# A change to a kernel

A Trainium2 kernel in raw Bass. Each change is traced through the code before it is run; then its result is given, and at the end why.

## The inputs

From the reference program:

~~~python
D_MODEL = 1024
BATCH = 1
SEQ = 256
DEPTH = 2
PLE_DIM = 256
ROPE_THETA = 500000.0
NORM_EPS = 1e-6
Q_BLOCK = 128
DA_HEADS = 4
DA_DQK = 64
DA_DV = 2 * DA_DQK
DA_ROT = DA_DQK // 4
SSD_HEADS = 8
SSD_HEADDIM = 64
SSD_DINNER = SSD_HEADS * SSD_HEADDIM
SSD_GROUPS = 2
SSD_DSTATE = 128
SSD_CONV = 4
SSD_CHUNK = 128
SSD_CONV_DIM = SSD_DINNER + 2 * SSD_GROUPS * SSD_DSTATE
GLA_HEADS = 4
GLA_DK = 64
GLA_DV = 128
GLA_GATE_RANK = 16
GLA_GATE_NORMALIZER = 16.0
GLA_CHUNK = 64
DA_WIDTH = DA_HEADS * DA_DV
GLA_WIDTH = GLA_HEADS * GLA_DV
MIX_WIDTH = DA_WIDTH + SSD_DINNER + GLA_WIDTH
D_FF = -(-8 * D_MODEL // (3 * 256)) * 256
IN_SIZES = (
    DA_HEADS * 2 * DA_DQK,
    DA_HEADS * 2 * DA_DQK,
    DA_WIDTH,
    SSD_DINNER,
    SSD_CONV_DIM,
    SSD_HEADS,
    GLA_HEADS * GLA_DK,
    GLA_HEADS * GLA_DK,
    GLA_WIDTH,
    GLA_WIDTH,
    GLA_GATE_RANK,
)
IN_COLS = sum(IN_SIZES)
IN_SPLITS = tuple(int(v) for v in np.cumsum(IN_SIZES)[:-1])
DEPTH_2 = 1
def setup_inputs(seed=0):
    out = dict(first_inputs(seed))
    for name, value in second_inputs(seed + 1).items():
        if name != "x":
            out[name + "_2"] = value
    return out
def setup_inputs(seed=0):
    import zlib
    import numpy as np
    out = dict(_drawn_inputs(seed))
    spreads = {}
    factors = {'da_q_norm': 3.383,
     'da_k_norm': 4.221,
     'da_lambda_q1': 2.843,
     'da_sub_norm': 3.709,
     'ssd_norm': 2.718,
     'gla_b_gate': 5.251,
     'gla_norm': 3.696,
     'norm1_g_2': 3.499,
     'hg_lower_bounds_2': 3.283,
     'hg_norm_g_2': 5.91,
     'conv_b_2': 3.985,
     'lru_b_r_2': 8.0,
     'lru_b_i_2': 7.051,
     'norm2_g_2': 3.295,
     'b_group_2': 4.441,
     'b_router_2': 5.323,
     'final_g_2': 2.818}
    for name, (base, spread) in spreads.items():
        noise = np.random.default_rng([zlib.crc32(name.encode()), seed]).standard_normal(out[name].shape)
        drawn = base * np.exp(spread * noise) if base else spread * noise
        out[name] = __import__('jax').numpy.asarray(drawn.astype(out[name].dtype))
    for name, factor in factors.items():
        out[name] = (out[name] * factor).astype(out[name].dtype)
    return out
~~~

## The kernel

This version passes the check below. Parts that the changes do not touch are left out, as marked.

~~~python
import math
from contextlib import ExitStack
import concourse.bass as bass
from concourse import mybir
import numpy as np
F32 = mybir.dt.float32
I32 = mybir.dt.int32
ACT = mybir.ActivationFunctionType
ALU = mybir.AluOpType
AX = mybir.AxisListType
P = 128
D = 1024
KD = D // P
SEQ = 256
NT = SEQ // P
DEPTH = 2
EPS = 1e-6
SLOT = 4096
NB = 3
NPS = 8
# ... lines 21 to 29 left out
NM = 16
# ... lines 31 to 33 left out
NG, EPG = 4, 8
NE = NG * EPG
DE = 512
KE = DE // P
SL = 64
PAIRS = NE // 2
NXS = 8
# ... lines 41 to 51 left out
def unit_tiles(first, last):
    return [(("unit", u), 1) for u in range(first, last + 1)]
SECOND_TILES = (
    [("m1", 4), ("hf", 4), ("hq", 2)]
    + [tile for i in range(4) for tile in ((("lx", i), 2), (("lev", i), 2))]
# ... lines 57 to 63 stand in the diff
    for name, count in [("cp", 2)]:
        first[name] = n
# ... lines 66 to 74 left out
        first[name] = n
        n += count
    return first, n
TILE, N_TILES = number_tiles()
ROWS1 = 58
CP1 = dict(an=0, fn=8, cw=16, cb=48, gb=56)
CP2 = dict(n1=0, lb=8, cw=16, cb=48, br=56, bi=64, lam=72)
# ... lines 82 to 89 stand in the diff
    w = d["w_in"][layer].rearrange("(k p) n -> p k n", p=P)
    T = lambda name: TILE[name, layer]
# ... lines 92 to 143 left out
def program(nc, d, out):
    LOADS = first_loads(d, 0) + first_loads(d, 1) + second_loads(d)
# ... lines 146 to 152 left out
    N_LOADS = len(LOADS)
# ... lines 154 to 157 left out
    with ExitStack() as ctx:
        def sb(name, shape, dt=F32):
            return ctx.enter_context(nc.sbuf_tensor(name, shape, dt))
        sems = {}
        def sem(name):
            if name not in sems:
                sems[name] = ctx.enter_context(nc.semaphore(name))
            return sems[name]
        ring = sb("weights", [P, NB, SLOT])
        h = sb("h", [P, NT, D])
        hmeta = sb("h_meta", [P, D])
# ... lines 169 to 175 stand in the diff
        cp2 = sb("cp2", [P, 80])
        gw2 = sb("gw2", [GLA_RANK, DEPTH, 256])
        wrt = sb("wrt", [P, KD, NG + NE])
        ident = sb("ident", [P, P])
        tri = sb("tri", [P, P])
        tri64 = sb("tri64", [P, P])
        ones = sb("ones", [P, P])
# ... lines 183 to 193 left out
        passes = sb("passes", [P, 1], I32)
        place_i = sb("place_i", [P, SL], I32)
# ... lines 196 to 198 left out
        st2 = sb("st2", [P, 64])
        mhalf = sb("mhalf", [P, 64])
        s8 = sb("s8", [P, 32, 32])
        arena = sb("arena", [P, 22400])
        psum = [ctx.enter_context(nc.psum_tensor(f"bank{i}", [P, 512], F32)) for i in range(NPS)]
# ... lines 204 to 206 left out
            def take(self, *shape):
                n = int(np.prod(shape))
                v = arena[:, self.at:self.at + n]
                self.at += n
                assert self.at <= 22400, self.at
                if len(shape) == 2:
                    v = v.rearrange("p (a b) -> p a b", a=shape[0])
                elif len(shape) == 3:
                    v = v.rearrange("p (a b c) -> p a b c", a=shape[0], b=shape[1])
                elif len(shape) == 4:
                    v = v.rearrange("p (a b c e) -> p a b c e", a=shape[0], b=shape[1], c=shape[2])
                return v
# ... lines 219 to 241 left out
        mflat = mix[:, :, :].rearrange("p a b -> p (a b)")
# ... lines 243 to 268 left out
        S = c.take(2, HG_H, P)
# ... lines 270 to 285 left out
        mTt = mflat[:, 1024:3072].rearrange("p (a b) -> p a b", a=KD)
# ... lines 287 to 289 left out
        c = Carve(4 * SLOT)
        yE = c.take(D)
# ... lines 292 to 298 stand in the diff
        hidT = mflat[:, 1152:1664].rearrange("p (k n) -> p k n", k=KE)
        xsE = mflat[:, 1664:2688].rearrange("p (k n) -> p k n", k=KD)
# ... lines 301 to 306 stand in the diff
        def bc1v(layer, name):
            o, n = BC1[name]
            return bc[:, layer * NBC1 + o:layer * NBC1 + o + n]
        def bc2v(name):
            o, n = BC2[name]
            return bc[:, o:o + n]
        def slot(ch, k, n, off=0):
# ... lines 314 to 317 left out
            def next(self, name, by=1):
                self.seen[name] = self.seen.get(name, 0) + by
                return self.seen[name]
        def psum_full(tile):
            return sem(f"psum_full{tile % NPS}")
        def psum_free(tile):
            return sem(f"psum_free{tile % NPS}")
        def fills(tile):
            return tile // NPS + 1
# ... lines 327 to 339 left out
        def _(sp):
            sp.dma_start(h[:, :, :], d["x"][0].rearrange("(t p) n -> p t n", p=P)).then_inc(sem("x_loaded"), 16)
            for ch, (parts, _) in enumerate(LOADS):
                if ch >= NB:
                    kind, at = freed[ch - NB]
# ... lines 345 to 348 left out
                for off, k, nn, src, *part in parts:
                    dst = slot(ch, k, nn, off)
                    if part:
                        dst = dst[:, :, part[0][0]:part[0][1]]
# ... lines 353 to 370 left out
            def ring_free(q):
                kind, at = freed[N_LOADS - NB + q]
# ... lines 373 to 391 left out
            for k in range(KE):
                for e in range(2):
                    i = 6 * PAIRS - 2 + e
                    sp.dma_start(expert_slot[i % NXS][:, D * k:D * k + D], wsrc[4 + e][NE - 2 + e][:, D * k:D * k + D]).then_inc(sem(f"last_down{k}"), 16)
            sp.wait_ge(sem("passes_ready"), 1)
            n_passes = sp.value_load(passes[0:1, 0:1], min_val=1, max_val=MAX_PASSES)
            with sp.If(n_passes > 1):
                with sp.Fori(1, n_passes) as turn:
                    with sp.Fori(0, PAIRS) as i:
                        n = turn * PAIRS + i
                        for c6 in range(6):
                            if c6 % 2 == 0:
# ... lines 404 to 410 stand in the diff
        def _(g):
            n = Counts()
            g.memset(ident[:, :], 0.0).then_inc(sem("g_zero"), 1)
            g.memset(ones[:, :], 1.0).then_inc(sem("g_zero"), 1)
# ... lines 415 to 437 left out
                g.tensor_tensor(st2[:, at:at + cols], st1[:, at:at + cols], mhalf[:, 0:cols], ALU.pow).then_inc(sem("power_done"), 1)
# ... lines 439 to 442 left out
            for layer in range(DEPTH):
# ... lines 444 to 456 left out
                if layer == DEPTH - 1:
                    rsqrt(1, 2)
# ... lines 459 to 465 stand in the diff
                if layer == 0:
                    layer_rows(g, 1, "bc1_loaded")
                    g.dma_start(hmeta[0:NM, :], d["meta_tokens_2"]).then_inc(sem("route_weights_loaded"), 16)
                    g.dma_start(wrt[:, :, 0:NG], d["w_group_2"][0].rearrange("(p k) n -> p k n", p=P),
                                allow_slow_non_contiguous=True).then_inc(sem("route_weights_loaded"), 16)
                    for q in range(NG):
                        g.dma_start(wrt[:, :, NG + EPG * q:NG + EPG * q + EPG], d["w_router_2"][0, q].rearrange("(p k) n -> p k n", p=P),
                                    allow_slow_non_contiguous=True).then_inc(sem("route_weights_loaded"), 16)
# ... lines 474 to 480 left out
        def _(pe):
            n = Counts()
            mm = nc.tensor.matmul
            def claim(tile):
                if tile >= NPS:
                    pe.wait_ge(psum_free(tile - NPS), fills(tile - NPS))
                return psum[tile % NPS]
# ... lines 488 to 505 left out
            def transposes(tile, src, cols, q=P):
                b = claim(tile)
                for j, at in enumerate(cols):
                    ins = nc.tensor.transpose(b[:, q * j:q * j + q], src[0:q, at:at + P], ident[0:q, 0:q])
                ins.then_inc(psum_full(tile), 1)
            def turn(tile, src, t, ready):
                pe.wait_ge(sem(ready), n.next(ready))
                for half in range(2):
                    transposes(tile + 2 * t + half, src[:, t, :], [512 * half + P * j for j in range(4)])
# ... lines 515 to 517 left out
            def rows_out(tile, ch, k_chunks, lhs, apart, first_rows=None, lhs_tile=None, ahead={}):
                banks = [claim(tile + i) for i in range(4)]
                last = k_chunks - 1
                order = [(k, (0, 1)) for k in range(k_chunks - apart)]
                order += [(k, (t,)) for t in range(NT) for k in range(k_chunks - apart, k_chunks)]
                for k, turns in order:
                    c_ = ch + k // 4
                    if k % 4 == 0 and 0 in turns:
                        pe.wait_ge(chunk_full(c_), full_at[c_])
                    if lhs_tile is not None and 0 in turns and k >= k_chunks - NPS:
                        pe.wait_ge(psum_free(lhs_tile + k), fills(lhs_tile + k))
                    if k in ahead and 0 in turns:
                        ahead[k]()
                    if first_rows is not None and turns == (1,) and k == last:
                        first_rows()
                    w = slot(c_, min(4, k_chunks - (k - k % 4)), D)
                    for t in turns:
                        for half in range(2):
                            i = 2 * t + half
                            ins = mm(banks[i][:, :], lhs(k, t), w[:, k % 4, 512 * half:512 * half + 512], start=(k == 0), stop=(k == last))
                            if k == last:
                                ins.then_inc(psum_full(tile + i), 1)
                    if k % 4 == 3 and k != last and 1 in turns:
                        ins.then_inc(sem("chunks_used"), 1)
                return ch + (k_chunks + 3) // 4
# ... lines 543 to 909 left out
            for m in range(KD):
# ... lines 911 to 914 left out
                if m % 2:
                    ins.then_inc(psum_full(TILE["ub"] + m // 2), 1)
# ... lines 917 to 942 stand in the diff
                pe.wait_ge(sem("pick_ready"), n + 1)
                if before is not None:
                    pe.wait_ge(sem("y_ready"), before)
                for q in range(2):
                    for c4 in range(4):
                        for t in range(NT):
                            ins = mm(psum[2 + q][:, P * c4:P * c4 + P], xn[:, t, 512 * q + P * c4:512 * q + P * c4 + P], pick[:, t, :],
                                     start=(t == 0), stop=(t == NT - 1))
                    ins.then_inc(sem("xs_full"), 1)
            def landed(n, c6):
                if isinstance(n, int):
                    at, times = (6 * n + c6) % NXS, (6 * n + c6) // NXS + 1
                    if n < PAIRS - 1 or c6 < 4:
                        pe.wait_ge(sem(f"expert_chunk{at}"), 16 * times)
                else:
                    at = c6
                    before = 6 * PAIRS // NXS
                    pe.wait_ge(sem(f"expert_chunk{at}"), n * 16 + 16 * (1 + before - PAIRS))
                return expert_slot[at]
# ... lines 962 to 967 stand in the diff
                return ins
            def sum_up(n, first, turns=range(NT)):
                pe.wait_ge(sem("y_ready"), n * 2 + 2)
                pe.wait_ge(sem("pickT_ready"), n + 1)
                for t in turns:
                    for half in range(2):
                        ins = mm(psum[4 + 2 * t + half][:, :], pickT[:, P * t:P * t + P], yE[:, 512 * half:512 * half + 512],
                                 start=first, stop=True, skip_group_check=True)
                return ins
# ... lines 977 to 983 stand in the diff
                expand(n, 0, 0).then_inc(sem("gate_full"), 1)
# ... lines 985 to 999 left out
                    pe.wait_ge(sem("xs_ready"), n * 2 + 4)
# ... lines 1001 to 1013 left out
                else:
                    for half in range(2):
# ... lines 1016 to 1022 stand in the diff
                    pe.wait_ge(sem("passes_ready"), 1)
                    n_passes = pe.value_load(passes[0:1, 0:1], min_val=1, max_val=MAX_PASSES)
# ... lines 1025 to 1031 left out
        def _(act):
            n = Counts()
            def copy(dst, tile, src, func=ACT.Copy, **kw):
                act.wait_ge(psum_full(tile), fills(tile))
                act.activation(dst, src, func, **kw).then_inc(psum_free(tile), 1)
# ... lines 1037 to 1162 left out
            def copy_unit(u):
                dst, func = ((ly, ACT.Copy), (ga, ACT.Sigmoid), (gb, ACT.Sigmoid))[u // 4]
# ... lines 1165 to 1197 left out
            act.activation(ra, ra, ACT.Exp).then_inc(sem("a_ready"), 1)
            copy_unit(4)
            act.wait_ge(sem("sq_ready"), n.next("sq_ready"))
# ... lines 1201 to 1209 stand in the diff
                    act.wait_ge(sem("hid_ready"), n)
                act.activation(silE, psum[0][:, :], ACT.Silu).then_inc(sem("sil_ready"), 1)
            for i in range(PAIRS):
                pair(i, True)
            act.wait_ge(sem("passes_ready"), 1)
# ... lines 1215 to 1220 left out
        def _(v):
            n = Counts()
            TT, TS, STT = nc.vector.tensor_tensor, nc.vector.tensor_scalar, nc.vector.scalar_tensor_tensor
            def bank(tile):
                return psum[tile % NPS]
            def rsqrt(cols, width):
                TS(st1[:, 0:cols], st1[:, 0:cols], 1.0 / width, EPS, ALU.mult, ALU.add).then_inc(sem("power_asked"), 1)
                v.wait_ge(sem("power_done"), n.next("power_done"))
            def sum_squares(t):
                nc.vector.tensor_tensor_reduce(out=xn[:, t, :], in0=h[:, t, :], in1=h[:, t, :], scale=1.0, scalar=0.0,
                                               op0=ALU.mult, op1=ALU.add, accum_out=st1[:, t:t + 1]).then_inc(sem("dve_step"), 1)
                v.wait_ge(sem("dve_step"), n.next("dve_step"))
                TS(st1[:, t:t + 1], st1[:, t:t + 1], 1.0 / D, EPS, ALU.mult, ALU.add).then_inc(sem("power_asked"), 1)
            def scaled(t):
                v.wait_ge(sem("power_done"), n.next("power_done"))
                TS(xn[:, t, :], h[:, t, :], st2[:, t:t + 1], None, ALU.mult).then_inc(sem("xn_ready"), 1)
            def scaled_rows(t, gain_row, dst, k):
                v.wait_ge(sem("power_done"), n.next("power_done"))
                STT(dst, h[:, t, :].rearrange("p (j k) -> p j k", k=k), st2[:, t:t + 1], gain_row.rearrange("p (j k) -> p j k", k=k),
                    ALU.mult, ALU.mult).then_inc(sem("xn_ready"), 1)
            def norm_evac(tile, t, gain):
                for half in range(2):
                    k = tile + 2 * t + half
                    v.wait_ge(psum_full(k), fills(k))
                    src = bank(k)[:, :].rearrange("p (j t) -> p j t", j=4)
                    dst = xT[:, 4 * half:4 * half + 4, NM + P * t:NM + P * t + P]
                    if gain is None:
                        nc.vector.tensor_copy(dst, src).then_inc(psum_free(k), 1)
                    else:
                        TT(dst, src, gain[:, 4 * half:4 * half + 4].unsqueeze(2).to_broadcast([P, 4, P]), ALU.mult).then_inc(psum_free(k), 1)
            def add_rows(tile, t):
                for half in range(2):
                    k = tile + 2 * t + half
                    dst = h[:, t, 512 * half:512 * half + 512]
# ... lines 1255 to 1263 left out
                    TT(s_, s_, ppv[:, t, o:o + 512], ALU.mult).then_inc(sem("dve_step"), 1)
                    v.wait_ge(sem("dve_step"), n.next("dve_step"))
                    TT(h[:, t, o:o + 512], h[:, t, o:o + 512], s_, ALU.add).then_inc(sem("dve_step"), 1)
                    v.wait_ge(sem("dve_step"), n.next("dve_step"))
# ... lines 1268 to 1272 left out
            for layer in range(DEPTH):
# ... lines 1274 to 1296 left out
                    nc.vector.tensor_copy(posf[:, :], pos[:, :]).then_inc(sem("dve_step"), 1)
                    v.wait_ge(sem("dve_step"), n.next("dve_step"))
                    TT(ang[:, :, :], posf[:, :].unsqueeze(2).to_broadcast([P, NT, 8]), frq[:, :].unsqueeze(1).to_broadcast([P, NT, 8]), ALU.mult).then_inc(sem("dve_step"), 1)
                    v.wait_ge(sem("dve_step"), n.next("dve_step"))
                    TS(angk[:, :, :], ang[:, :, :], 1.0 / (2 * math.pi), None, ALU.mult).then_inc(sem("dve_step"), 1)
                    v.wait_ge(sem("dve_step"), n.next("dve_step"))
                    TS(angk[:, :, :], angk[:, :, :], 12582912.0, None, ALU.add).then_inc(sem("dve_step"), 1)
                    v.wait_ge(sem("dve_step"), n.next("dve_step"))
                    TS(angk[:, :, :], angk[:, :, :], 12582912.0, None, ALU.subtract).then_inc(sem("dve_step"), 1)
                    v.wait_ge(sem("dve_step"), n.next("dve_step"))
                    for part in (6.28125, 0.0019350051879882812, 3.0199158e-07):
                        STT(ang[:, :, :], angk[:, :, :], -part, ang[:, :, :], ALU.mult, ALU.add).then_inc(sem("dve_step"), 1)
                        v.wait_ge(sem("dve_step"), n.next("dve_step"))
# ... lines 1310 to 1314 left out
                    TT(xn[:, t, :], tm[:, t, 0:1024], tm[:, t, 0:1024], ALU.mult).then_inc(sem("dve_step"), 1)
                    v.wait_ge(sem("dve_step"), n.next("dve_step"))
                    nc.vector.reduce_sum(st1[:, 16 * t:16 * t + 16], xn[:, t, :].rearrange("p (h d) -> p h d", d=DQK), axis=AX.X).then_inc(sem("dve_step"), 1)
                    v.wait_ge(sem("dve_step"), n.next("dve_step"))
                    TS(st1[:, 16 * t:16 * t + 16], st1[:, 16 * t:16 * t + 16], 1.0 / DQK, EPS, ALU.mult, ALU.add).then_inc(sem("power_asked"), 1)
                def qk_turned(t):
                    v.wait_ge(sem("power_done"), n.next("power_done"))
                    TT(qk[t], qk[t], st2[:, 16 * t:16 * t + 16].unsqueeze(2).to_broadcast([P, 16, DQK]), ALU.mult).then_inc(sem("dve_step"), 1)
                    v.wait_ge(sem("dve_step"), n.next("dve_step"))
                    for i, name in enumerate(("gq", "gk")):
                        TT(qk[t][:, 8 * i:8 * i + 8, :], qk[t][:, 8 * i:8 * i + 8, :],
                                bc1v(layer, name).unsqueeze(1).to_broadcast([P, 8, DQK]), ALU.mult).then_inc(sem("dve_step"), 1)
                        v.wait_ge(sem("dve_step"), n.next("dve_step"))
# ... lines 1328 to 1331 left out
                    TT(r[0], x1, c_, ALU.mult).then_inc(sem("dve_step"), 1)
                    v.wait_ge(sem("dve_step"), n.next("dve_step"))
                    TT(r[1], x2, s_, ALU.mult).then_inc(sem("dve_step"), 1)
                    v.wait_ge(sem("dve_step"), n.next("dve_step"))
                    TT(r[2], x2, c_, ALU.mult).then_inc(sem("dve_step"), 1)
                    v.wait_ge(sem("dve_step"), n.next("dve_step"))
                    TT(r[3], x1, s_, ALU.mult).then_inc(sem("dve_step"), 1)
                    v.wait_ge(sem("dve_step"), n.next("dve_step"))
                    TT(x1, r[0], r[1], ALU.subtract).then_inc(sem("dve_step"), 1)
                    v.wait_ge(sem("dve_step"), n.next("dve_step"))
# ... lines 1342 to 1352 left out
                        TS(cx[:, m, :], xbc[:, m, 0:SEQ], cpl[:, 16 + m:17 + m], cpl[:, 48 + m:49 + m], ALU.mult, ALU.add).then_inc(sem("dve_step"), 1)
                        v.wait_ge(sem("dve_step"), n.next("dve_step"))
                        for j in range(1, CONV):
                            STT(cx[:, m, :], xbc[:, m, j:j + SEQ], cpl[:, 16 + 8 * j + m:17 + 8 * j + m], cx[:, m, :], ALU.mult, ALU.add).then_inc(sem("dve_step"), 1)
                            v.wait_ge(sem("dve_step"), n.next("dve_step"))
# ... lines 1358 to 1367 left out
                                TS(dst[:, :, 0:P], src[:, :, 0:P], DQK ** -0.5, None, ALU.mult).then_inc(sem("dve_step"), 1)
                                v.wait_ge(sem("dve_step"), n.next("dve_step"))
# ... lines 1370 to 1372 left out
                    nc.vector.reduce_max(s8[:, 9, 0:8], sc[t], axis=AX.X).then_inc(sem("dve_step"), 1)
                    v.wait_ge(sem("dve_step"), n.next("dve_step"))
# ... lines 1375 to 1379 left out
                    nc.vector.reduce_sum(s8[:, 10, 0:8], s_, axis=AX.X).then_inc(sem("dve_step"), 1)
# ... lines 1381 to 1629 left out
                if layer == 0:
# ... lines 1631 to 1636 left out
                    TT(xf[:, :], xf[:, :], tri[:, :], ALU.mult).then_inc(sem("dve_step"), 1)
                    v.wait_ge(sem("dve_step"), n.next("dve_step"))
                    for i, b in enumerate(LEVELS):
                        TS(lev[:, i, :], xf[:, :], float(b), None, ALU.is_ge).then_inc(sem("dve_step"), 1)
                        v.wait_ge(sem("dve_step"), n.next("dve_step"))
                        STT(lev[:, i, :], xf[:, :], float(2 * b), lev[:, i, :], ALU.is_lt, ALU.mult).then_inc(sem("dve_step"), 1)
# ... lines 1643 to 1648 stand in the diff
                    TT(hid[:, f, :], sil[:, f % 2, :], bank(k)[:, SEQ:2 * SEQ], ALU.mult).then_inc(psum_free(k), 1)
                if layer == DEPTH - 1:
                    k = TILE["mm"]
                    v.wait_ge(psum_full(k), fills(k))
                    TT(xT[:, 0:8, 0:NM], bank(k)[:, 0:P].rearrange("p (k t) -> p k t", k=8),
                            cp2[:, 0:8].unsqueeze(2).to_broadcast([P, 8, NM]), ALU.mult).then_inc(psum_free(k), 1)
# ... lines 1655 to 1680 left out
            def level_diff(i):
                b2 = 2 * LEVELS[i]
                gv = g2.rearrange("p (n b) -> p n b", b=b2)
                w2 = wlev[i % 2].rearrange("p h t -> p (h t)")
# ... lines 1685 to 1770 left out
            for t in range(NT):
# ... lines 1772 to 1774 left out
                if t == 0:
                    v.wait_ge(sem("late_rows_loaded"), 16 * 5)
                TT(oa[:, t, :], oa[:, t, :], bc2v("hgn"), ALU.mult).then_inc(sem("dve_step"), 1)
# ... lines 1778 to 1781 left out
            v.sem_inc(sem("oa_ready"), 1)
            for t in range(NT):
# ... lines 1784 to 1789 stand in the diff
                v.wait_ge(psum_free(TILE["unit", u]), fills(TILE["unit", u]))
            TT(gel, ly, ly, ALU.mult).then_inc(sem("dve_step"), 1)
            v.wait_ge(sem("dve_step"), n.next("dve_step"))
            TS(gel, gel, 0.044715, 1.0, ALU.mult, ALU.add).then_inc(sem("dve_step"), 1)
# ... lines 1794 to 1834 left out
            for i in range(4):
# ... lines 1836 to 1839 left out
                TT(gb[:, 2 * i:2 * i + 2, :], gb[:, 2 * i:2 * i + 2, :], bank(k)[:, :].rearrange("p (m t) -> p m t", m=2), ALU.mult).then_inc(psum_free(k), 1)
                v.wait_ge(psum_free(k), fills(k))
                TT(mTt[:, 2 * i:2 * i + 2, :], ga[:, 2 * i:2 * i + 2, :], gb[:, 2 * i:2 * i + 2, :], ALU.add).then_inc(sem("merged_ready"), 1)
                v.wait_ge(sem("merged_ready"), n.next("merged_ready"))
# ... lines 1844 to 1940 stand in the diff
                for t in range(NT):
                    for e in range(2):
                        r_ = rank[:, t, bass.ds(i * 2 + e, 1)]
                        ins = TS(pick[:, t, SL * e:SL * e + SL], place, r_, None, ALU.is_equal)
                ins.then_inc(sem("pick_ready"), 1)
            def pick_weights(i, n, before):
                if before is not None:
                    v.wait_ge(sem("pickT_full"), before)
                for t in range(NT):
                    for e in range(2):
                        r_ = rank[:, t, bass.ds(i * 2 + e, 1)]
                        g_ = gate[:, t, bass.ds(i * 2 + e, 1)]
                        ins = TS(pickw[:, t, SL * e:SL * e + SL], place, r_, g_, ALU.is_equal, ALU.mult)
                ins.then_inc(sem("pickw_ready"), 1)
# ... lines 1955 to 1961 stand in the diff
                TT(hidE.rearrange("p (m j) -> p j m", m=KE), silE.rearrange("p (j m) -> p j m", m=KE),
# ... lines 1963 to 1968 left out
            def rows_back(n):
# ... lines 1970 to 1981 stand in the diff
                if i + 1 < PAIRS:
                    rows_in(i + 1)
# ... lines 1984 to 2001 left out
            for t in range(NT):
                v.wait_ge(sem("sum_done"), t + 1)
                for half in range(2):
                    dst = h[:, t, 512 * half:512 * half + 512]
# ... lines 2006 to 2032 left out
~~~

## The check

Each version is built for the chip and then run in the instruction-level simulator with its race detector on. The run must end, and the outputs must be finite and agree with the reference within bounds. A version can fail by a data race, a semaphore race, a deadlock, NaN or inf, wrong values, a read of memory that it has not written, or a refusal by the build. The simulator fills memory that was never written with NaN and refuses most reads of bytes that still belong to an earlier tile.

## Change 1, to the kernel above

~~~diff
--- before.py
+++ after.py
@@ -57,7 +57,7 @@
     + [(("hi", 0), 1), (("lev", 4), 2), (("hi", 1), 1), (("lev", 5), 2), ("hkm", 1), ("hk0", 1), (("hi", 2), 1), (("lev", 6), 2),
        (("hog", 0), 1), ("hsm", 1), ("hs0", 1), (("lev", 7), 2), (("hog", 1), 1)]
     + unit_tiles(0, 0) + [("ho", 2)] + unit_tiles(1, 2) + [("oaT", 2)] + unit_tiles(3, 3) + [("lr_r", 8), ("lr_i", 8)]
-    + unit_tiles(4, 11) + [("ua", 4), ("ub", 4), ("wo2", 4), ("m2", 4), ("rt", 1), ("rk", 1)]
+    + unit_tiles(4, 11) + [("ua", 4), ("ub", 4), ("wo2", 4), ("m2", 4), ("rt", 2), ("rk", 2)]
 )
 def number_tiles():
     first, n = {}, 0
@@ -82,8 +82,8 @@
 BC1 = dict(gq=(0, 64), gk=(64, 64), lq1=(128, 64), lk1=(192, 64), lq2=(256, 64), lk2=(320, 64),
            gsub=(384, 128), dtb=(512, 8), alog=(520, 8), dsk=(528, 8), ssdn=(536, 512), glan=(1048, 128))
 NBC1 = 1176
-BC2 = dict(hgn=(0, 512), n2=(512, 1024), fin=(1536, 1024), bg=(2560, 4), brt=(2564, 32))
-NBC2 = 2596
+BC2 = dict(hgn=(0, 512), fin=(512, 1024), bg=(1536, 4), brt=(1540, 32))
+NBC2 = 1572
 def lambda_init(layer):
     return 0.8 - 0.6 * math.exp(-0.3 * layer)
 def first_loads(d, layer):
@@ -169,7 +169,8 @@
         xT = sb("xT", [P, KM, NTOK])
         xn = sb("xn", [P, NT, D])
         mix = sb("mix", [P, NT, MIX])
-        bc = sb("bc", [P, NBC2])
+        bc = sb("bc", [P, max(DEPTH * NBC1, NBC2)])
+        g2c = sb("g2c", [P, KD])
         prow1 = mix[:, 0, 0:P]
         prow2 = mix[:, 0, P:2 * P]
         cp1 = sb("cp1", [P, DEPTH * ROWS1])
@@ -292,7 +293,6 @@
         pickw = c.take(NT, 2 * SL)
         pickT = c.take(NT * P)
         rank = c.take(NT, NE)
-        place = c.take(SL)
         assert c.at <= 22400 - SLOT
         hidE = mflat[:, 128:640]
         silE = mflat[:, 640:1152]
@@ -301,6 +301,14 @@
         pick = mflat[:, 2688:2944].rearrange("p (t n) -> p t n", t=NT)
         gate = mflat[:, 2944:3008].rearrange("p (t n) -> p t n", t=NT)
         chosen = mflat[:, 3008:3072].rearrange("p (t n) -> p t n", t=NT)
+        logits = mflat[:, 0:72].rearrange("p (t e) -> p t e", t=NT)
+        place = s8[:, 28:30, :].rearrange("p a b -> p (a b)")
+        order = s8[:, 27, :]
+        masked = s8[:, 6:8, :]
+        first, second = s8[:, 8:10, :], s8[:, 10:12, :]
+        group = s8[:, 12:14, 0:NG]
+        penalty = s8[:, 12:14, NG:2 * NG]
+        small = s8[:, 14:16, :]
         ring_slots = [ring[:, (N_LOADS - NB + q) % NB, :] for q in range(NB)]
         expert_slot = [early_slot, ring_slots[0], *[arena_slots[:, i, :] for i in range(4)], ring_slots[1], ring_slots[2]]
         assert (6 * PAIRS) % NXS == 0
@@ -404,7 +412,7 @@
                                 chunk_used(n - 1, c6)
                             expert_load(c6, c6, i)
             for t in range(NT):
-                sp.wait_ge(sem("xn_ready"), NT * (2 * DEPTH + 2) + t + 1)
+                sp.wait_ge(sem("xn_ready"), NT * (2 * DEPTH + 1) + t + 1)
                 sp.dma_start(out[0, P * t:P * t + P, :], xn[:, t, :]).then_inc(sem("out_stored"), 16)
             sp.wait_ge(sem("out_stored"), 16 * NT)
         @block.gpsimd
@@ -459,7 +467,8 @@
                 g.wait_ge(sem("ptm_free"), n.next("ptm_free"))
                 g.dma_start(ptm[:, :, :], d["p"][layer, 0].rearrange("(t p) n -> p t n", p=P)).then_inc(sem("p_loaded"), 16)
                 if layer == DEPTH - 1:
-                    for name, key in (("hgn", "hg_norm_g_2"), ("n2", "norm2_g_2"), ("bg", "b_group_2")):
+                    g.dma_start(g2c[:, :], d["norm2_g_2"][0].rearrange("(p k) -> p k", p=P)).then_inc(sem("late_rows_loaded"), 16)
+                    for name, key in (("hgn", "hg_norm_g_2"), ("bg", "b_group_2")):
                         g.dma_start(bc2v(name), d[key][0].partition_broadcast(P)).then_inc(sem("late_rows_loaded"), 16)
                     g.dma_start(bc2v("fin"), d["final_g_2"].partition_broadcast(P)).then_inc(sem("late_rows_loaded"), 16)
                     g.dma_start(bc2v("brt"), d["b_router_2"][0].rearrange("g e -> (g e)").partition_broadcast(P)).then_inc(sem("late_rows_loaded"), 16)
@@ -917,26 +926,41 @@
             ch += 2
             def merged():
                 pe.wait_ge(sem("merged_ready"), n.next("merged_ready"))
-            ch = rows_out(TILE["wo2"], ch, KD, lambda k, t: mTt[:, k, P * t:P * t + P], 2, lambda: turn(TILE["m2"], xn, 0, "xn_ready"),
+            ch = rows_out(TILE["wo2"], ch, KD, lambda k, t: mTt[:, k, P * t:P * t + P], 4,
                           ahead={0: merged, 2: merged, 4: merged, 6: merged})
-            pe.wait_ge(sem("route_weights_loaded"), 16 * 6)
-            pe.wait_ge(sem("late_rows_loaded"), 16 * 5)
-            b = claim(TILE["rt"])
+            assert ch == N_LOADS, (ch, N_LOADS)
+            pe.wait_ge(sem("wrt_ready"), 1)
             for t in range(NT):
-                if t:
-                    turn(TILE["m2"], xn, 1, "xn_ready")
+                for half in range(2):
+                    pe.wait_ge(sem("m2_ready"), n.next("m2_ready"))
+                    transposes(TILE["m2"] + 2 * t + half, xn[:, t, :], [512 * half + P * j for j in range(4)])
                 turned(TILE["m2"], t)
+                b = claim(TILE["rt"] + t)
                 for k in range(KD):
-                    ins = mm(b[:, 64 * t:64 * t + NG + NE], xT[:, k, NM + P * t:NM + P * t + P], wrt[:, k, :], start=(k == 0), stop=(k == KD - 1))
-            ins.then_inc(psum_full(TILE["rt"]), 1)
-            assert ch == N_LOADS, (ch, N_LOADS)
-            pe.wait_ge(sem("chosen_ready"), n.next("chosen_ready"))
+                    ins = mm(b[:, 0:NG + NE], xT[:, k, NM + P * t:NM + P * t + P], wrt[:, k, :], start=(k == 0), stop=(k == KD - 1))
+                ins.then_inc(psum_full(TILE["rt"] + t), 1)
+            pe.wait_ge(sem("chosen_ready"), 1)
             b = claim(TILE["rk"])
-            mm(b[:, 0:NE], tri[:, :], chosen[:, 0, :], start=True, stop=True)
-            mm(b[:, NE:2 * NE], tri[:, :], chosen[:, 1, :], start=True, stop=False)
-            mm(b[:, NE:2 * NE], ones[:, :], chosen[:, 0, :], start=False, stop=True)
-            mm(b[:, 2 * NE:3 * NE], ones[:, :], chosen[:, 0, :], start=True, stop=False)
-            mm(b[:, 2 * NE:3 * NE], ones[:, :], chosen[:, 1, :], start=False, stop=True).then_inc(psum_full(TILE["rk"]), 1)
+            mm(b[:, 0:NE], tri[:, :], chosen[:, 0, :], start=True, stop=True).then_inc(psum_full(TILE["rk"]), 1)
+            b = claim(TILE["rk"] + 1)
+            mm(b[:, 0:NE], ones[:, :], chosen[:, 0, :], start=True, stop=False)
+            pe.wait_ge(sem("chosen_ready"), 2)
+            mm(b[:, 0:NE], tri[:, :], chosen[:, 1, :], start=False, stop=True).then_inc(psum_full(TILE["rk"] + 1), 1)
+            def gather_first(t):
+                pe.wait_ge(sem("first_pick_ready"), t + 1)
+                for q in range(2):
+                    for c4 in range(4):
+                        ins = mm(psum[2 + q][:, P * c4:P * c4 + P], xn[:, t, 512 * q + P * c4:512 * q + P * c4 + P], pick[:, t, :],
+                                 start=(t == 0 and c4 == 0), stop=(t == NT - 1), skip_group_check=True)
+                    if t == NT - 1:
+                        ins.then_inc(sem("xs_full"), 1)
+            gather_first(0)
+            pe.wait_ge(psum_free(TILE["rk"]), fills(TILE["rk"]))
+            b = psum[TILE["rk"] % NPS]
+            mm(b[:, 0:NE], ones[:, :], chosen[:, 0, :], start=True, stop=False)
+            mm(b[:, 0:NE], ones[:, :], chosen[:, 1, :], start=False, stop=True).then_inc(sem("count_full"), 1)
+            gather_first(1)
+            pe.wait_ge(sem("count_read"), 1)
             for i in range(NPS):
                 pe.wait_ge(psum_free(N_TILES - NPS + i), fills(N_TILES - NPS + i))
             def gather(n, before):
@@ -962,6 +986,8 @@
             def expand(n, chunk, bank):
                 w = [landed(n, chunk + e).rearrange("p (k n) -> p k n", k=KD) for e in range(2)]
                 for k in range(KD):
+                    if k == KD // 2 and chunk == 0:
+                        pe.wait_ge(sem("xs_ready"), n * 2 + 2)
                     for e in range(2):
                         ins = mm(psum[bank][SL * e:SL * e + SL, :], xsE[:, k, SL * e:SL * e + SL], w[e][:, k, :],
                                  start=(k == 0), stop=(k == KD - 1), skip_group_check=True)
@@ -977,7 +1003,7 @@
             def pair(n, turn0):
                 if not turn0:
                     gather(n, n * 2)
-                pe.wait_ge(sem("xs_ready"), n * 2 + 2)
+                pe.wait_ge(sem("xs_ready"), n * 2 + 1)
                 if not turn0 or n:
                     pe.wait_ge(sem("hidT_ready"), n)
                     pe.wait_ge(sem("pickT_ready"), n)
@@ -1016,7 +1042,6 @@
                         for k in range(KE):
                             ins = down(half, k)
                         ins.then_inc(sem("y_full"), 1)
-            gather(0, None)
             for i in range(PAIRS):
                 pair(i, True)
                 if i == 0:
@@ -1201,9 +1226,13 @@
             act.activation(th, th, ACT.Sqrt).then_inc(sem("sq_done"), 1)
             for u in range(5, UNITS):
                 copy_unit(u)
-            act.wait_ge(sem("route_exp_asked"), n.next("route_exp_asked"))
-            act.activation(s8[:, 2:4, 0:NG], s8[:, 2:4, 0:NG], ACT.Exp)
-            act.activation(s8[:, 4, 0:2], s8[:, 4, 0:2], ACT.Exp).then_inc(sem("route_exp"), 1)
+            for t in range(NT):
+                for half in range(2):
+                    tile = TILE["m2"] + 2 * t + half
+                    copy(xT[:, 4 * half:4 * half + 4, NM + P * t:NM + P * t + P], tile,
+                         psum[tile % NPS][:, :].rearrange("p (j t) -> p j t", j=4))
+            act.wait_ge(sem("route_exp_asked"), 1)
+            act.activation(small[:, :, 8:8 + NG + 1], small[:, :, 8:8 + NG + 1], ACT.Exp).then_inc(sem("route_exp"), 1)
             def pair(n, turn0):
                 act.wait_ge(sem("gate_full"), n + 1)
                 if not turn0 or n:
@@ -1643,6 +1672,12 @@
                         v.wait_ge(sem("dve_step"), n.next("dve_step"))
                     nc.vector.tensor_copy(lev[:, 7, :], ident[:, :]).then_inc(sem("dve_step"), 1)
                     v.wait_ge(sem("dve_step"), n.next("dve_step"))
+                    nc.vector.tensor_copy(place, place_i[:, :]).then_inc(sem("dve_step"), 1)
+                    v.wait_ge(sem("dve_step"), n.next("dve_step"))
+                    TS(order, place[:, 0:NE], 64.0, None, ALU.subtract).then_inc(sem("dve_step"), 1)
+                    v.wait_ge(sem("dve_step"), n.next("dve_step"))
+                    TS(place, place, 1.0, None, ALU.add).then_inc(sem("dve_step"), 1)
+                    v.wait_ge(sem("dve_step"), n.next("dve_step"))
                 for f in range(KF):
                     k = T("ffn") + f
                     v.wait_ge(sem("silu_done"), n.next("silu_done"))
@@ -1784,6 +1819,7 @@
                 k = TILE["oaT"] + t
                 v.wait_ge(psum_full(k), fills(k))
                 nc.vector.tensor_copy(oaT[:, :, P * t:P * t + P], bank(k)[:, :].rearrange("p (j t) -> p j t", j=4)).then_inc(psum_free(k), 1)
+            TT(wrt[:, :, :], wrt[:, :, :], g2c[:, :].unsqueeze(2).to_broadcast([P, KD, NG + NE]), ALU.mult).then_inc(sem("wrt_ready"), 1)
             lru_conv(6, KD)
             v.sem_inc(sem("xc_ready"), 1)
             for u in range(4):
@@ -1844,97 +1880,88 @@
             for t in range(NT):
                 add_rows(TILE["wo2"], t)
                 sum_squares(t)
-                scaled_rows(t, bc2v("n2"), xn[:, t, :].rearrange("p (k j) -> p j k", k=KD), KD)
-                norm_evac(TILE["m2"], t, None)
-            k = TILE["rt"]
-            v.wait_ge(psum_full(k), fills(k))
-            lg = mflat[:, 0:72].rearrange("p (t e) -> p t e", t=2)
-            bias = bc[:, 2560:2596].unsqueeze(1).to_broadcast([P, NT, NG + NE])
-            TT(lg, bank(k)[:, 0:P].rearrange("p (t e) -> p t e", t=2)[:, :, 0:NG + NE], bias, ALU.add).then_inc(psum_free(k), 1)
-            v.wait_ge(psum_free(k), fills(k))
-            iof = s8[:, 15, 0:8]
-            for i in range(8):
-                v.memset(s8[:, 15, i:i + 1], float(i) - 64.0).then_inc(sem("dve_step"), 1)
-                v.wait_ge(sem("dve_step"), n.next("dve_step"))
+                v.wait_ge(sem("power_done"), n.next("power_done"))
+                for half in range(2):
+                    TS(xn[:, t, 512 * half:512 * half + 512].rearrange("p (k j) -> p k j", k=4),
+                       h[:, t, :].rearrange("p (j k) -> p k j", k=KD)[:, 4 * half:4 * half + 4, :],
+                       st2[:, t:t + 1], None, ALU.mult).then_inc(sem("m2_ready"), 1)
             def first_max(val, w, mx, hot, at):
-                b3 = [P, NT, w]
+                eq = s8[:, 2, 0:w]
                 nc.vector.reduce_max(mx, val, axis=AX.X).then_inc(sem("dve_step"), 1)
                 v.wait_ge(sem("dve_step"), n.next("dve_step"))
-                TT(hot, val, mx.unsqueeze(2).to_broadcast(b3), ALU.is_equal).then_inc(sem("dve_step"), 1)
-                v.wait_ge(sem("dve_step"), n.next("dve_step"))
-                TT(hot, hot, iof[:, 0:w].unsqueeze(1).to_broadcast(b3), ALU.mult).then_inc(sem("dve_step"), 1)
-                v.wait_ge(sem("dve_step"), n.next("dve_step"))
-                nc.vector.tensor_reduce(at, hot, AX.X, ALU.min).then_inc(sem("dve_step"), 1)
-                v.wait_ge(sem("dve_step"), n.next("dve_step"))
-                TT(hot, iof[:, 0:w].unsqueeze(1).to_broadcast(b3), at.unsqueeze(2).to_broadcast(b3), ALU.is_equal).then_inc(sem("dve_step"), 1)
-                v.wait_ge(sem("dve_step"), n.next("dve_step"))
-            gl = lg[:, :, 0:NG]
-            gmx, gat, ghot = s8[:, 5, 0:2], s8[:, 5, 2:4], s8[:, 6:8, 0:NG]
-            first_max(gl, NG, gmx, ghot, gat)
-            TT(s8[:, 2:4, 0:NG], gl, gmx.unsqueeze(2).to_broadcast([P, NT, NG]), ALU.subtract).then_inc(sem("dve_step"), 1)
-            v.wait_ge(sem("dve_step"), n.next("dve_step"))
-            sel = s8[:, 9:11, 0:8]
-            tmp = s8[:, 11:13, 0:8]
-            for g_ in range(NG):
-                dst = sel if g_ == 0 else tmp
-                TT(dst, lg[:, :, NG + EPG * g_:NG + EPG * g_ + EPG], ghot[:, :, g_:g_ + 1].to_broadcast([P, NT, EPG]), ALU.mult).then_inc(sem("dve_step"), 1)
-                v.wait_ge(sem("dve_step"), n.next("dve_step"))
-                if g_:
-                    TT(sel, sel, tmp, ALU.add).then_inc(sem("dve_step"), 1)
-                    v.wait_ge(sem("dve_step"), n.next("dve_step"))
-            m1, a1, h1 = s8[:, 5, 4:6], s8[:, 5, 6:8], s8[:, 13:15, 0:8]
-            m2, a2, h2 = s8[:, 5, 8:10], s8[:, 5, 10:12], s8[:, 16:18, 0:8]
-            first_max(sel, EPG, m1, h1, a1)
-            STT(sel, h1, -3e38, sel, ALU.mult, ALU.add).then_inc(sem("dve_step"), 1)
-            v.wait_ge(sem("dve_step"), n.next("dve_step"))
-            first_max(sel, EPG, m2, h2, a2)
-            TT(s8[:, 4, 0:2], m2, m1, ALU.subtract).then_inc(sem("route_exp_asked"), 1)
-            v.wait_ge(sem("route_exp_asked"), n.next("route_exp_asked"))
-            hs = s8[:, 19:21, 0:8]
-            TT(hs, h1, h2, ALU.add).then_inc(sem("dve_step"), 1)
-            v.wait_ge(sem("dve_step"), n.next("dve_step"))
-            for g_ in range(NG):
-                TT(chosen[:, :, EPG * g_:EPG * g_ + EPG], hs, ghot[:, :, g_:g_ + 1].to_broadcast([P, NT, EPG]), ALU.mult).then_inc(sem("dve_step"), 1)
-                v.wait_ge(sem("dve_step"), n.next("dve_step"))
-            v.sem_inc(sem("chosen_ready"), 1)
-            nc.vector.tensor_copy(place, place_i[:, :]).then_inc(sem("dve_step"), 1)
-            v.wait_ge(sem("dve_step"), n.next("dve_step"))
-            v.wait_ge(sem("route_exp"), n.next("route_exp"))
-            ps_, w1, w2_ = s8[:, 18, 0:2], s8[:, 18, 2:4], s8[:, 18, 4:6]
-            nc.vector.reduce_sum(ps_, s8[:, 2:4, 0:NG], axis=AX.X).then_inc(sem("dve_step"), 1)
-            v.wait_ge(sem("dve_step"), n.next("dve_step"))
-            STT(ps_, s8[:, 4, 0:2], 1.0, ps_, ALU.add, ALU.mult).then_inc(sem("dve_step"), 1)
-            v.wait_ge(sem("dve_step"), n.next("dve_step"))
-            nc.vector.reciprocal(w1, ps_).then_inc(sem("dve_step"), 1)
-            v.wait_ge(sem("dve_step"), n.next("dve_step"))
-            TT(w2_, w1, s8[:, 4, 0:2], ALU.mult).then_inc(sem("dve_step"), 1)
-            v.wait_ge(sem("dve_step"), n.next("dve_step"))
-            TT(h1, h1, w1.unsqueeze(2).to_broadcast([P, NT, 8]), ALU.mult).then_inc(sem("dve_step"), 1)
-            v.wait_ge(sem("dve_step"), n.next("dve_step"))
-            TT(h2, h2, w2_.unsqueeze(2).to_broadcast([P, NT, 8]), ALU.mult).then_inc(sem("dve_step"), 1)
-            v.wait_ge(sem("dve_step"), n.next("dve_step"))
-            TT(h1, h1, h2, ALU.add).then_inc(sem("dve_step"), 1)
-            v.wait_ge(sem("dve_step"), n.next("dve_step"))
-            for g_ in range(NG):
-                TT(gate[:, :, EPG * g_:EPG * g_ + EPG], h1, ghot[:, :, g_:g_ + 1].to_broadcast([P, NT, EPG]), ALU.mult).then_inc(sem("dve_step"), 1)
-                v.wait_ge(sem("dve_step"), n.next("dve_step"))
-            k = TILE["rk"]
-            v.wait_ge(psum_full(k), fills(k))
-            TT(rank, bank(k)[:, 0:2 * NE].rearrange("p (t e) -> p t e", t=NT), chosen, ALU.mult).then_inc(sem("dve_step"), 1)
-            nc.vector.reduce_max(s8[:, 19, 0:1], bank(k)[:, 2 * NE:3 * NE], axis=AX.X).then_inc(psum_free(k), 1)
-            v.wait_ge(psum_free(k), fills(k))
-            v.wait_ge(sem("dve_step"), n.next("dve_step"))
-            TS(rank, rank, float(SL - 1), None, ALU.add).then_inc(sem("dve_step"), 1)
-            v.wait_ge(sem("dve_step"), n.next("dve_step"))
+                STT(eq, val, mx, order[:, 0:w], ALU.is_equal, ALU.mult).then_inc(sem("dve_step"), 1)
+                v.wait_ge(sem("dve_step"), n.next("dve_step"))
+                nc.vector.tensor_reduce(at, eq, AX.X, ALU.min).then_inc(sem("dve_step"), 1)
+                v.wait_ge(sem("dve_step"), n.next("dve_step"))
+                TS(hot, order[:, 0:w], at, None, ALU.is_equal).then_inc(sem("dve_step"), 1)
+                v.wait_ge(sem("dve_step"), n.next("dve_step"))
+            for t in range(NT):
+                k = TILE["rt"] + t
+                v.wait_ge(psum_full(k), fills(k))
+                TT(logits[:, t, :], bank(k)[:, 0:NG + NE], bc[:, BC2["bg"][0]:BC2["bg"][0] + NG + NE], ALU.add).then_inc(psum_free(k), 1)
+                v.wait_ge(psum_free(k), fills(k))
+                gl, sm = logits[:, t, 0:NG], small[:, t, :]
+                first_max(gl, NG, sm[:, 0:1], group[:, t, :], sm[:, 1:2])
+                TS(penalty[:, t, :], group[:, t, :], 3e38, 3e38, ALU.mult, ALU.subtract).then_inc(sem("dve_step"), 1)
+                v.wait_ge(sem("dve_step"), n.next("dve_step"))
+                TT(masked[:, t, :].rearrange("p (g e) -> p g e", g=NG), logits[:, t, NG:].rearrange("p (g e) -> p g e", g=NG),
+                   penalty[:, t, :].unsqueeze(2).to_broadcast([P, NG, EPG]), ALU.add).then_inc(sem("dve_step"), 1)
+                v.wait_ge(sem("dve_step"), n.next("dve_step"))
+                first_max(masked[:, t, :], NE, sm[:, 2:3], first[:, t, :], sm[:, 3:4])
+                STT(masked[:, t, :], first[:, t, :], -3e38, masked[:, t, :], ALU.mult, ALU.add).then_inc(sem("dve_step"), 1)
+                v.wait_ge(sem("dve_step"), n.next("dve_step"))
+                first_max(masked[:, t, :], NE, sm[:, 4:5], second[:, t, :], sm[:, 5:6])
+                TT(chosen[:, t, :], first[:, t, :], second[:, t, :], ALU.add).then_inc(sem("chosen_ready"), 1)
+            def ranks(t):
+                k = TILE["rk"] + t
+                v.wait_ge(sem("chosen_ready"), t + 1)
+                v.wait_ge(psum_full(k), fills(k))
+                TT(rank[:, t, :], bank(k)[:, 0:NE], chosen[:, t, :], ALU.mult).then_inc(sem("dve_step"), 1)
+                v.wait_ge(sem("dve_step"), n.next("dve_step"))
+            def first_picks(t):
+                for e in range(2):
+                    ins = TS(pick[:, t, SL * e:SL * e + SL], place, rank[:, t, e:e + 1], None, ALU.is_equal)
+                ins.then_inc(sem("first_pick_ready"), 1)
+            ranks(0)
+            v.sem_inc(psum_free(TILE["rk"]), 1)
+            first_picks(0)
+            ranks(1)
+            first_picks(1)
+            v.sem_inc(psum_free(TILE["rk"] + 1), 1)
+            v.sem_inc(sem("rank_shifted"), 1)
+            v.sem_inc(sem("pick_ready"), 1)
             cnt, np_ = s8[:, 19, 0:1], s8[:, 20, 0:1]
-            v.memset(np_, 1.0).then_inc(sem("dve_step"), 1)
-            v.wait_ge(sem("dve_step"), n.next("dve_step"))
-            for lim in range(SL, SEQ, SL):
-                STT(np_, cnt, float(lim), np_, ALU.is_gt, ALU.add).then_inc(sem("dve_step"), 1)
-                v.wait_ge(sem("dve_step"), n.next("dve_step"))
-            nc.vector.tensor_copy(passes[:, :], np_).then_inc(sem("dve_step"), 1)
-            v.wait_ge(sem("dve_step"), n.next("dve_step"))
-            v.sem_inc(sem("passes_ready"), 1)
+            v.wait_ge(sem("count_full"), 1)
+            nc.vector.reduce_max(cnt, bank(TILE["rk"])[:, 0:NE], axis=AX.X).then_inc(sem("count_read"), 1)
+            v.wait_ge(sem("count_read"), 1)
+            def gates():
+                for t in range(NT):
+                    TS(small[:, t, 8:8 + NG], logits[:, t, 0:NG], small[:, t, 0:1], None, ALU.subtract)
+                ins = TT(small[:, :, 8 + NG], small[:, :, 4], small[:, :, 2], ALU.subtract)
+                ins.then_inc(sem("route_exp_asked"), 1)
+                v.wait_ge(sem("route_exp"), 1)
+                total, w1, w2 = small[:, :, 16], small[:, :, 17], small[:, :, 18]
+                nc.vector.reduce_sum(total, small[:, :, 8:8 + NG], axis=AX.X).then_inc(sem("dve_step"), 1)
+                v.wait_ge(sem("dve_step"), n.next("dve_step"))
+                STT(total, small[:, :, 8 + NG], 1.0, total, ALU.add, ALU.mult).then_inc(sem("dve_step"), 1)
+                v.wait_ge(sem("dve_step"), n.next("dve_step"))
+                nc.vector.reciprocal(w1, total).then_inc(sem("dve_step"), 1)
+                v.wait_ge(sem("dve_step"), n.next("dve_step"))
+                TT(w2, w1, small[:, :, 8 + NG], ALU.mult).then_inc(sem("dve_step"), 1)
+                v.wait_ge(sem("dve_step"), n.next("dve_step"))
+                for t in range(NT):
+                    TS(gate[:, t, :], first[:, t, :], small[:, t, 17:18], None, ALU.mult).then_inc(sem("dve_step"), 1)
+                    v.wait_ge(sem("dve_step"), n.next("dve_step"))
+                    STT(gate[:, t, :], second[:, t, :], small[:, t, 18:19], gate[:, t, :], ALU.mult, ALU.add).then_inc(sem("dve_step"), 1)
+                    v.wait_ge(sem("dve_step"), n.next("dve_step"))
+            def count_passes():
+                v.memset(np_, 1.0).then_inc(sem("dve_step"), 1)
+                v.wait_ge(sem("dve_step"), n.next("dve_step"))
+                for lim in range(SL, SEQ, SL):
+                    STT(np_, cnt, float(lim), np_, ALU.is_gt, ALU.add).then_inc(sem("dve_step"), 1)
+                    v.wait_ge(sem("dve_step"), n.next("dve_step"))
+                nc.vector.tensor_copy(passes[:, :], np_).then_inc(sem("passes_ready"), 1)
+                v.wait_ge(sem("passes_ready"), 1)
             def pick_rows(i, n, before):
                 if before is not None:
                     v.wait_ge(sem("xs_full"), before)
@@ -1955,7 +1982,8 @@
             def rows_in(n):
                 for q in range(2):
                     v.wait_ge(sem("xs_full"), n * 2 + q + 1)
-                    nc.vector.tensor_copy(xsE[:, 4 * q:4 * q + 4, :], psum[2 + q][:, :].rearrange("p (k n) -> p k n", k=4)).then_inc(sem("xs_ready"), 1)
+                    TT(xsE[:, 4 * q:4 * q + 4, :], psum[2 + q][:, :].rearrange("p (k n) -> p k n", k=4),
+                       g2c[:, 4 * q:4 * q + 4].unsqueeze(2).to_broadcast([P, 4, P]), ALU.mult).then_inc(sem("xs_ready"), 1)
             def hidden(n):
                 v.wait_ge(sem("sil_ready"), n + 1)
                 v.wait_ge(sem("up_full"), n + 1)
@@ -1970,12 +1998,11 @@
                 for half in range(2):
                     v.wait_ge(sem("y_full"), n * 2 + half + 1)
                     nc.vector.tensor_copy(yE[:, 512 * half:512 * half + 512], psum[2 + half][:, :]).then_inc(sem("y_ready"), 1)
-            TS(rank, rank, float(SL), None, ALU.subtract).then_inc(sem("rank_shifted"), 1)
-            v.wait_ge(sem("rank_shifted"), 1)
-            pick_rows(0, 0, None)
+            rows_in(0)
+            pick_rows(1, 1, None)
+            gates()
             pick_weights(0, 0, None)
-            rows_in(0)
-            pick_rows(1, 1, 2)
+            count_passes()
             n_passes = v.value_load(passes[0:1, 0:1], min_val=1, max_val=MAX_PASSES)
             for i in range(PAIRS):
                 hidden(i)
~~~

### Trace

1. Hunks in order.
- Tiles: `rt` and `rk` go from 1 to 2 each.
- `BC2` loses `n2`, so `fin` sits at 512, `bg` at 1536 and `brt` at 1540. `bc` is max(2352, 1572) = 2352 columns, and `g2c` [128, 8] is new.
- `place` moves from the arena to s8 rows 28-29. `order`, `masked`, `first`, `second`, `group`, `penalty`, `small` and `logits` become named views.
- SP's final `xn_ready` threshold drops by NT.
- Pool loads `g2c` in place of `n2`.
- PE: `apart` is 4, `wrt_ready` and `m2_ready` are new, and `rt`, `rk` and the count are split. `gather_first` fills psum[2] and psum[3].
- `expand` and `pair` split the `xs_ready` wait.
- ACT evacuates `m2` and does one Exp.
- DVE: place/order are built in layer 0, `wrt` is scaled, routing runs per t, the first picks come early, and `rows_in` multiplies by `g2c`.

2. Does the gain survive its move? `xn` chunk k, column j holds h[8j+k]. After transposing, partition p of chunk k is feature 8p+k. `wrt` is loaded as "(p k) n" and `g2c` as "(p k) -> p k", so both index feature 8p+k. Scaling `wrt` gives the old logits. In `rows_in`, chunk 4q+c4 has the same partition meaning, and `g2c[:, 4 * q:4 * q + 4]` matches it. The expert input keeps its gain.

3. Who orders the in-place scaling of `wrt`? For `g2c`, DVE has passed `v.wait_ge(sem("late_rows_loaded"), 16 * 5)`, and there are still five DMAs: g2c, hgn, bg, fin, brt. For `wrt`, PE's wait on `route_weights_loaded` at 96 is removed, and no printed DVE wait on that semaphore replaces it. The same semaphore also covers `hmeta`. With six DMAs in flight on one semaphore, of its counts only the full 96 proves that `hmeta` landed (the Trainium skill's DMA page on shared semaphores). The `hmeta` read feeds tile `mm`, which DVE evacuates before this point, so a reader there has likely already waited for 96. That line is left out. PE itself is covered by `pe.wait_ge(sem("wrt_ready"), 1)`.

4. Rows of `bc`: `BC2["bg"][0]` is 1536, plus 36 gives 1572, and bg with brt is contiguous. The new columns lie inside the range that the old n2 and fin loads already overwrote. SBUF use shrinks by 244 columns and grows by 8.

5. `rows_out` with apart 4: k 0..3 run for both turns, then t=0 runs k 4..7, then t=1 runs k 4..7. At k=3, `1 in turns` holds and `chunks_used` rises once; k=7 does not increment, as with 2. The second chunk's wait is at k=4, turn 0. The `ahead` keys 0, 2, 4, 6 each fire once in turn 0. The counts are intact.

6. `xn_ready`: the old count was 6 norms times 2; m2 now uses `m2_ready`, leaving 5 times 2 = 10. SP waits for 10+t+1, where 2*DEPTH+1 = 5. Each half's TS increments `m2_ready`, giving 1..4, and PE consumes 1..4. The TS runs after `power_done`, and `sum_squares` waited on its own `dve_step` before that. Pool's power request count is unchanged.

7. Claims: with N = N_TILES, m2 = N-8, rt = N-4, rk = N-2. claim(rt) needs N-12 = wo2+0 and rt+1 needs wo2+1. claim(rk) needs wo2+2 and rk+1 needs wo2+3. `add_rows` frees all four. claim(m2+i) needs ub+i, read before `merged_ready`. ACT's `copy` waits for psum_full and increments psum_free, which `turned` consumes. The old `xT` readers are earlier matmuls on PE, and those complete in order before the transposes.

8. Routing arithmetic: `order` = 0..31 minus 64, all negative. `eq` is (val==mx)*order, and its min is the first index. Penalty is 3e38-3e38 = 0 for the chosen group and -3e38 elsewhere. After the first hit is lowered by 3e38, the second max is still in the group. Nothing exceeds the fp32 range. Each step is followed by a `dve_step` wait. `mx` and `at` are [P,1] pointer scalars, legal for STT and TS. No s8 rows collide: 2, 6-7, 8-9, 10-11, 12-13, 14-15, 19, 20, 27, 28-29.

9. Ranks: formerly rank + 63 - 64 met place 0..63. Now the raw rank meets place 1..64. An unchosen expert gives 0, which matches nothing. A later pass subtracting 64 still works. `rk`: tri on chosen 0; `rk+1`: ones on chosen 0 plus tri on chosen 1, the second after `chosen_ready` 2. This equals the old values.

10. Do `place` and `order` survive from layer 0? Their writes are chained by `dve_step`. The iota writing `place_i` and any other use of s8 rows 27-29 are in left-out lines. Printed uses reach row 20 only.

11. `gather_first` flags: for each q the first c4 at t=0 clears the whole bank's bits. c4 1..3 find clear bits and overwrite, and t=1 adds onto all four. The PSUM page states exactly this for one start per bank with disjoint columns. The per-c4 start at t=0 would also have cleared earlier columns' bits; here it does not.

12. Are banks 2 and 3 free at that moment? The wait on the last eight tiles comes only afterwards. If they hold m2, `turned` covered them. If they hold rt, logits were read before `chosen_ready` 2. Only if rk or rk+1 lies in bank 2 or 3 would the count or rank matmuls clash. SECOND_TILES sums to 95, but the first-layer counts are left out, so N mod 8 cannot be formed. This stays open.

13. Hang hunt. DVE: ranks(0), free rk, picks 0, ranks(1), picks 1, then wait `count_full`. PE: rk, rk+1, gather 0 after pick 1, psum_free(rk), count, gather 1 after pick 2, then `count_read`. No cycle. DVE frees rk+1 before waiting for the count, so PE's loop over eight frees ends. ACT needs `route_exp_asked`, which `gates` gives after `rows_in(0)`, whose `xs_full` 1 and 2 come from gather 1. `count_passes` precedes `hidden(0)` and depends on no other engine.

14. `pick_rows(1, 1, None)` overwrites `pick`; `rows_in(0)` has just waited for `xs_full` 2, which closes the reads by PE. The bare `sem_inc` on `pick_ready` makes 1, for which nobody waits any more. Gather(1) needs 2, raised by a TS completion. `rank_shifted` likewise follows waited ranks.

15. `gates`: two TS and one TT, with the increment on the last; DVE is strict FIFO, so the increment stands for all three. ACT rewrites columns 8..12 of `small`, and DVE waits for `route_exp`. Weights: 1/(sum*(1+e)), then times e, as before.

16. `expand`: xs_ready 2n+1 covers k 0..3, and at k=4 with chunk 0 the wait is for 2n+2. The up expansion comes later in PE order. Banks 2 and 3 are reused only after the first expansion in the printed order. `rows_in` has one PSUM input, one SBUF input and an fp32 SBUF output, which is legal.

17. Weighing: no printed line yields a fault. The riskiest new access is the early write to psum[2] and psum[3], closed for m2 and rt banks by `turned` and by `pe.wait_ge(sem("chosen_ready"), 2)`. The unseen bank number of rk and the unseen DVE wait for `wrt` are the remaining doubts. The forecast is a pass.

Verdict before the run: it passes the check (chance of passing: 77 in 100).

### Result

The version passed the check. It also gave the right result on a Trainium2 chip.

## Why change 1 passed

A near version failed with a data race:

~~~text
PsumBankConflict: PSUM bank conflict (core 0): DVE READ(bank1) and the earlier PE WRITE(bank1) both use PSUM bank 1, partitions 0-31, and nothing orders them: the earlier instruction is PE instruction #2678 and engine DVE is only synchronized with PE instructions through #2669.
Prior Instruction I-3921 :  PE Matmult out=[dt.float32@bank1_set+32:[[512, 128], [1, 32]]] in=[dt.float32@mix_set+3008:[[3072, 128], [1, 32]], dt.float32@ones_set:[[128, 128], [1, 128]]] start_tensor_calc=True stop_tensor_calc=False tile_size=(128, 128) tile_position=(0, 0) 
[cut]
~~~

From that version to this one:

~~~diff
--- before.py
+++ after.py
@@ -952,11 +952,14 @@
                     for c4 in range(4):
                         ins = mm(psum[2 + q][:, P * c4:P * c4 + P], xn[:, t, 512 * q + P * c4:512 * q + P * c4 + P], pick[:, t, :],
-                                 start=(t == 0), stop=(t == NT - 1), skip_group_check=True)
+                                 start=(t == 0 and c4 == 0), stop=(t == NT - 1), skip_group_check=True)
                     if t == NT - 1:
                         ins.then_inc(sem("xs_full"), 1)
             gather_first(0)
-            mm(b[:, NE:2 * NE], ones[:, :], chosen[:, 0, :], start=True, stop=False)
-            mm(b[:, NE:2 * NE], ones[:, :], chosen[:, 1, :], start=False, stop=True).then_inc(sem("count_full"), 1)
+            pe.wait_ge(psum_free(TILE["rk"]), fills(TILE["rk"]))
+            b = psum[TILE["rk"] % NPS]
+            mm(b[:, 0:NE], ones[:, :], chosen[:, 0, :], start=True, stop=False)
+            mm(b[:, 0:NE], ones[:, :], chosen[:, 1, :], start=False, stop=True).then_inc(sem("count_full"), 1)
             gather_first(1)
+            pe.wait_ge(sem("count_read"), 1)
             for i in range(NPS):
                 pe.wait_ge(psum_free(N_TILES - NPS + i), fills(N_TILES - NPS + i))
@@ -1925,10 +1928,11 @@
             ranks(1)
             first_picks(1)
+            v.sem_inc(psum_free(TILE["rk"] + 1), 1)
             v.sem_inc(sem("rank_shifted"), 1)
             v.sem_inc(sem("pick_ready"), 1)
             cnt, np_ = s8[:, 19, 0:1], s8[:, 20, 0:1]
             v.wait_ge(sem("count_full"), 1)
-            nc.vector.reduce_max(cnt, bank(TILE["rk"] + 1)[:, NE:2 * NE], axis=AX.X).then_inc(psum_free(TILE["rk"] + 1), 1)
-            v.wait_ge(psum_free(TILE["rk"] + 1), fills(TILE["rk"] + 1))
+            nc.vector.reduce_max(cnt, bank(TILE["rk"])[:, 0:NE], axis=AX.X).then_inc(sem("count_read"), 1)
+            v.wait_ge(sem("count_read"), 1)
             def gates():
                 for t in range(NT):
~~~

The easiest place to break is the count of tokens per expert, because it needs a PSUM bank while DVE is still reading ranks. The near version wrote it to columns `NE:2 * NE` of the `rk` + 1 tile. The message shows that write: PE #2678, `bank1_set+32`, inputs `chosen[:, 0, :]` and `ones`, start True. DVE was synchronized only through PE #2669. The DVE read is likely `ranks(1)` reading `bank(k)[:, 0:NE]`; the message does not name it. Disjoint columns do not help: the simulator message and the PSUM page both go by bank and 32-partition quadrant.

This version writes the count to the `rk` tile, after `pe.wait_ge(psum_free(TILE["rk"]), fills(TILE["rk"]))`. DVE raises that semaphore only after `ranks(0)` has waited for its read. The next DVE read of that bank follows `v.wait_ge(sem("count_full"), 1)`, while `ranks(1)` uses the other bank.

That free was given before the count existed, so the loop over eight frees cannot protect the count. `pe.wait_ge(sem("count_read"), 1)` does: bank 1 for `rk` + 1 puts `rk` in bank 0, which `expand(n, 0, 0)` writes next.

The same edit gives each gather bank one start. By the PSUM page, a start at every c4 would make t=1 overwrite earlier columns. That fault on its own: not run.

The trace in hindsight. The forecast was right. Step 13 came nearest: it lists psum_free(rk), then the count, then `count_read`, but as a hang hunt. No step asks whether the count's write can meet a DVE read in its bank, or whether the count's read precedes the first expansion, so the main risk was closed only in passing. Step 11 closed the start flags correctly.

No step's conclusion is false, but step 8 overstates one point: the logits add is followed by a `psum_free` wait, and the `chosen` add raises `chosen_ready`, for which DVE waits only in `ranks`, so not each step has a `dve_step` wait; the order holds all the same. Steps 3, 10 and 12 rested on left-out lines. The near message settles step 12: `rk` + 1 is bank 1, so `rk` is bank 0, the `m2` tiles are banks 2 to 5 and `rt` 6 and 7; `turned` covers banks 2 and 3. The passing run leaves no visible fault from the doubts on `wrt` and s8 rows 27 to 29, without showing their lines.

To carry over. When an extra matmul result is put in a PSUM bank that another engine still reads, check the wait before the write by bank, not by column, and check that a free given before that write is not the only guard on its later read.
